# A change to a kernel

A Trainium2 kernel in raw Bass. Each change is traced through the code before it is run; then its result is given, and at the end why.

## The inputs

From the reference program:

~~~python
D_MODEL = 1024
BATCH = 1
SEQ = 2048
DEPTH = 1
D_MIX = D_MODEL
HEAD_DIM = 64
D_A = D_MIX // 4
D_B = D_MIX // 4
D_C = D_MIX // 4
D_D = D_MIX - D_A - D_B - D_C
H_B = D_B // HEAD_DIM
H_C = D_C // HEAD_DIM
CONF_KERNEL = 31
LRU_CONV = 4
LRU_C = 8.0
SHORT_CONV = 3
LORA_W = 32
LORA_A = 32
LORA_G = 64
C_COLS = 3 * D_C + LORA_W + LORA_A + LORA_G
P_IN = 2 * D_A + 2 * D_B + C_COLS + 3 * D_D
RWKV_GN_EPS = 64e-5
N_EXPERTS = 64
TOP_K = 8
N_GROUPS = 8
TOPK_GROUPS = 4
E_PER_GROUP = N_EXPERTS // N_GROUPS
D_EXPERT = 256
D_SHARED = 256
ROUTED_SCALE = 2.5
MOE_BLOCK = 128
ALPHA = (2.0 * DEPTH) ** 0.25
BETA = (8.0 * DEPTH) ** -0.25
LN_EPS = 1e-5
kernel_name = "hybrid_conv_lru_rwkv7_shortconv_moe_deepnorm"
~~~

The reference program's inputs, by name, type and shape:

~~~text
x: float32 [1, 2048, 1024]
c: float32 [1, 1024]
w_mod: float32 [1, 1024, 6144]
b_mod: float32 [1, 6144]
w_in: float32 [1, 1024, 2688]
w_out: float32 [1, 1024, 1024]
conv_a: float32 [1, 31, 256]
conv_a_bias: float32 [1, 256]
ln_a_g: float32 [1, 256]
ln_a_b: float32 [1, 256]
conv_b: float32 [1, 4, 256]
conv_b_bias: float32 [1, 256]
w_rg: float32 [1, 4, 64, 64]
b_rg: float32 [1, 256]
w_ig: float32 [1, 4, 64, 64]
b_ig: float32 [1, 256]
lru_lambda: float32 [1, 256]
mu_c: float32 [1, 896]
w0: float32 [1, 256]
w_w2: float32 [1, 32, 256]
a0: float32 [1, 256]
w_a2: float32 [1, 32, 256]
w_g2: float32 [1, 64, 256]
k_k: float32 [1, 256]
k_a: float32 [1, 256]
r_k: float32 [1, 4, 64]
gn_g: float32 [1, 256]
gn_b: float32 [1, 256]
conv_d: float32 [1, 3, 256]
ln1_g: float32 [1, 1024]
ln1_b: float32 [1, 1024]
w_router: float32 [1, 1024, 64]
e_bias: float32 [1, 64]
w13: float32 [1, 64, 1024, 512]
w2: float32 [1, 64, 256, 1024]
ws13: float32 [1, 1024, 512]
ws2: float32 [1, 256, 1024]
ln2_g: float32 [1, 1024]
ln2_b: float32 [1, 1024]
~~~

## The kernel

This version passes the check below. Parts that the changes do not touch are left out, as marked.

~~~python
from contextlib import ExitStack
import concourse.bass as bass
from concourse import mybir
P = 128
D = 1024
DC = D // P
SEQ = 2048
TB = 512
NTB = SEQ // TB
NCH = TB // P
NPROJ = 2688
NPT = NPROJ // P
GRP = 3
NGRP = NPT // GRP
HALO_A, HALO_B, HALO_D = 30, 3, 2
NE = 64
# ... lines 17 to 20 left out
CAP = SEQ
# ... lines 22 to 35 left out
CV = {}
for _n, _w in (("conv_a", 62), ("conv_a_bias", 2), ("ln_a_g", 2), ("ln_a_b", 2), ("conv_b", 8),
               ("conv_b_bias", 2), ("b_rg", 2), ("b_ig", 2), ("lru_lambda", 2), ("mu_c", 7), ("w0", 2),
               ("a0", 2), ("k_k", 2), ("k_a", 2), ("r_k", 2), ("gn_g", 2), ("gn_b", 2), ("conv_d", 6)):
    CV[_n] = sum(w for _, w in CV.values()), _w
NCV = sum(w for _, w in CV.values())
# ... lines 42 to 44 left out
        self.sem, self.n, self.part = sem, 0, (part, sem.name)
    def mark(self, key, by=1):
        self.n += by
        Count.seen[self.part, key] = self.n
        return by
# ... lines 50 to 54 left out
def build(nc, t):
    top = ExitStack()
    def dram(name, shape, dt=F32):
        return nc.dram_tensor(name, shape, dt, kind="Internal").ap()
    U2 = dram("u2_rows", (SEQ + P, D))
    X1 = dram("x1_rows", (SEQ, D))
    YACC = dram("y_acc", (SEQ + P, D))
    LISTS = dram("expert_lists", ((NE + 1) * CAP, 2), I32)
    names = ["pe_steps", "act_steps", "dve_steps", "pool_steps", "x_loaded", "w_even_loaded", "w_odd_loaded",
             "params_loaded", "rows0_loaded", "rows1_loaded", "shared_w_loaded", "u2_stored", "shared_stored",
             "x1_even_stored", "x1_odd_stored"]
    handles = [top.enter_context(nc.semaphore(n)) for n in names]
# ... lines 67 to 72 stand in the diff
        eng.wait_ge(c.sem, c.at(key))
    def stepper(eng, c):
        def do(ins, key=None, wait=True):
            ins.then_inc(c.sem, c.mark(key if key is not None else ("step", c.n)))
            if wait:
                eng.wait_ge(c.sem, c.n)
        return do
    def sb(stack, name, shape, dt=F32):
        return stack.enter_context(nc.sbuf_tensor(name, shape, dt))
    bank = [top.enter_context(nc.psum_tensor(f"bank{i}", [P, 512], F32)) for i in range(8)]
    ident = sb(top, "ident", [P, P])
    ones = sb(top, "ones", [P, P])
    maskf = sb(top, "maskf", [P, 512])
    cum_sel = sb(top, "cum_sel", [P, NE])
    g2p1 = sb(top, "g2p1", [P, D])
    epsc = sb(top, "epsc", [P, 4])
# ... lines 89 to 95 left out
    tok_id = mb("tok_id", [P, SEQ // P], I32)
    eye2 = mb("eye2", [P, 64])
    cv = mb("cv", [P, NCV])
    chalf = mb("chalf", [P, 2])
    ebias = mb("ebias", [P, NE])
    shcol = mb("shcol", [P, DC])
    sccol = mb("sccol", [P, DC])
    wout = mb("wout", [P, DC, D])
# ... lines 104 to 106 left out
    g1p1 = mb("g1p1", [P, D])
    sc2p1 = mb("sc2p1", [P, D])
    sh2r = mb("sh2r", [P, D])
    ln1g = mb("ln1g", [P, D])
    ln1b = mb("ln1b", [P, D])
    hid = mb("hid", [P, 2, HALO_A + TB])
# ... lines 113 to 118 left out
    pc = mb("pc", [P, 7, 1 + TB])
    pclast = mb("pclast", [P, 7])
    tmp = [mb(f"tmp{i}", [P, 2, TB]) for i in range(7)]
    factors = mb("factors", [P, 8 * TB])
    kr = factors[:, 0:4 * TB].rearrange("p (t c j n) -> p t c j n", t=2, c=NCH, j=2)
# ... lines 124 to 127 left out
    dsc = mb("dsc", [P, 2, NCH, 2])
    small = mb("small", [P, 64])
# ... lines 130 to 148 left out
    def cvc(name, i=0):
        o, w = CV[name]
        assert i < w
        return cv[:, o + i:o + i + 1]
    def flat(a):
        return a[:, :, :].rearrange("p a b -> p (a b)")
    PE, AC, DV, PO, XL, WE, WO, PL, R0, R1, SL, ST, SS, X0, X1S = stage("setup")
    MC = 6 * D // 512
    taken[0] = 0
    wm = [cut(DC, 512) for _ in range(2)]
    crep = cut(DC, P)
    taken[0] = 0
    ut = cut(DC, TB)
    wb = [cut(DC, GRP * P) for _ in range(2)]
    rows = [flat(kh), flat(bh), g1p1[:, :], sh2r[:, :], sc2p1[:, :], g2p1[:, :]]
    brow = [flat(x) for x in (*tmp[0:5], yd)]
    listpat = kr[0:NE + 1, :, :, :, :].rearrange("p a b c d -> p (a b c d)").bitcast(I32)
    with nc.Block() as block:
        @block.gpsimd
        def _(pool):
            do = stepper(pool, PO)
            for a, v in ((ones, 1.0), (ident, 0.0), (maskf, 1.0), (levm, 0.0), (blk1, 0.0), (scan_keep, 1.0), (wri, 0.0),
                         (hid, 0.0), (xb, 0.0), (pd, 0.0), (pc, 0.0), (hlast, 0.0), (state, 0.0), (cum_sel, 0.0), (eye2, 0.0)):
                do(pool.memset(a[tuple([slice(None)] * len(a.shape))], v), ("set", a.name), wait=False)
# ... lines 173 to 196 left out
            do(pool.iota(tok_id[:, :], pattern=[[P, SEQ // P]], base=0, channel_multiplier=1))
            do(pool.memset(tw[:, :, :], 0))
            do(pool.iota(slot[:, :], pattern=[[P, TOPK]], base=NE * CAP + P, channel_multiplier=1))
            lp = listpat.rearrange("p (b n c) -> p b n c", n=P, c=2)
            do(pool.memset(lp[:, :, :, 1], 0))
            do(pool.iota(lp[:, :, :, 0], pattern=[[0, CAP // P // 2], [1, P]], base=SEQ, channel_multiplier=0), "list")
        @block.sync
        def _(sp):
            sp.dma_start(small[:, 0:DC], t["c"].rearrange("a (p c) -> p (a c)", c=DC)).then_inc(XL.sem, 16)
            w = t["w_mod"].rearrange("(p c) n -> p c n", c=DC)
            for j in range(MC):
                if j >= 2:
# ... lines 209 to 236 stand in the diff
            for g, nme in enumerate(("w_rg", "w_ig")):
                for h in range(4):
                    o = 64 * (h % 2)
                    load(wri[o:o + 64, g, h // 2, o:o + 64], t[nme][h])
# ... lines 241 to 255 stand in the diff
            for j in range(MC):
                c = (WE, WO)[j % 2]
                need(pe, c, j)
                if j >= 4:
                    need(pe, DV, ("mod", j - 4))
# ... lines 261 to 286 stand in the diff
            do(dve.tensor_scalar(z, y, 2.0, None, ALU.add))
            do(dve.reciprocal(z, z))
            do(dve.tensor_tensor(z, z, y, ALU.mult))
            do(dve.tensor_tensor(z2, z, z, ALU.mult))
            do(dve.memset(acc, 1.0 / 19))
            for n in range(17, 0, -2):
                do(dve.tensor_tensor(acc, acc, z2, ALU.mult))
                do(dve.tensor_scalar(acc, acc, 1.0 / n, None, ALU.add))
            do(dve.tensor_tensor(acc, acc, z, ALU.mult))
# ... lines 296 to 301 stand in the diff
    gm = cut(8, 4 * P)
    em = cut(8, P)
    xi = cut(8, P)
    xt = cut(8, P)
# ... lines 306 to 312 left out
    ws2 = cut(2, D)
    xr = [cut(D) for _ in range(2)]
    x1 = [flat(tmp[0]), flat(tmp[1])]
    u2 = flat(tmp[5])
    u2t = flat(tmp[6]).rearrange("p (c n) -> p c n", c=DC)
    ysh = flat(tmp[2])
# ... lines 319 to 321 left out
    TAIL = list(range(7, NPT))
    EVEN = lambda n: WE if n % 2 == 0 else WO
    def write_entries(pool):
        for j in range(TOPK):
            pool.indirect_dma_start(out=LISTS[:, :], out_offset=bass.IndirectOffsetOnAxis(ap=slot[:, j:j + 1], axis=0),
                                    in_=tw[:, j, :], in_offset=None).then_inc(lists_written, 16)
    with nc.Fori(0, NTB) as it:
      with nc.Block() as block:
        @block.sync
        def _(sp):
# ... lines 332 to 338 left out
            sp.dma_start(ws13, t["ws13"].rearrange("(p c) n -> p c n", c=DC)).then_inc(SL.sem, 16)
            sp.dma_start(ws2, t["ws2"].rearrange("(p c) n -> p c n", c=2)).then_inc(SL.sem, 16)
            def load_rows(tt):
                c = (R0, R1)[tt % 2]
# ... lines 343 to 346 left out
            sp.dma_start(ut, t["xt"][:, :, bass.ds(following * TB, TB)]).then_inc(XL.sem, 16)
            sp.dma_start(wb[0], t["w_in"][:, 0]).then_inc(XL.sem, 16)
            for tt in range(NCH):
                need(sp, DV, ("x1", tt))
                sp.dma_start(X1[bass.ds(it * TB + tt * P, P), :], x1[tt % 2]).then_inc((X0, X1S)[tt % 2].sem, (X0, X1S)[tt % 2].mark(tt, 16))
                if tt + 2 < NCH:
                    load_rows(tt + 2)
                need(sp, DV, ("u2", tt))
                sp.dma_start(U2[bass.ds(it * TB + tt * P, P), :], u2).then_inc(ST.sem, ST.mark(("u2", tt), 16))
                need(sp, AC, ("ysh", tt))
                sp.dma_start(YACC[bass.ds(it * TB + tt * P, P), :], ysh).then_inc(SS.sem, SS.mark(tt, 16))
            sp.wait_ge(XL.sem, 32)
            sp.wait_ge(ST.sem, ST.n)
# ... lines 360 to 362 left out
            sp.drain()
        @block.tensor
        def _(pe):
            def mark(mm, key):
                mm.then_inc(PE.sem, PE.mark(key))
            for n in range(NPT):
# ... lines 369 to 373 left out
                for c in range(DC):
                    if n == 0:
                        need(pe, DV, ("ut", c))
                    mm = pe.matmul(bank[n % 4][:, :], wb[g % 2][:, c, (n % GRP) * P:(n % GRP + 1) * P], ut[:, c, :],
# ... lines 378 to 410 left out
            for w in range(2):
# ... lines 412 to 423 left out
                for n in range(8):
                    cc, h = n // 4, n % 4
                    ct, o, ch = h // 2, 64 * (h % 2), 2 * w + cc
                    cs = slice(ch * P, (ch + 1) * P)
# ... lines 428 to 438 left out
                need(pe, PO, ("em", w, 0))
# ... lines 440 to 444 left out
                for lv in range(1, len(LEVELS)):
                    need(pe, PO, ("em", w, lv))
# ... lines 447 to 452 left out
                    if w == 1 and lv in (1, 3):
# ... lines 454 to 457 left out
                        for ct in range(2):
                            mm = pe.matmul(bank[7][:, :], ones[:, :], ya[:, ct, :] if lv == 1 else tmp[3][:, ct, :],
                                           start=(ct == 0), stop=(ct == 1))
                        mark(mm, "lam" if lv == 1 else "lav")
                    for cc in range(2):
                        need(pe, AC, ("pm", w, lv, cc))
                        need(pe, DV, ("xt", w, lv - 1, cc))
                        if lv < len(LEVELS) - 1:
                            for h in range(4):
                                n = 4 * cc + h
                                mm = pe.matmul(bank[3 + cc][:, h * P:(h + 1) * P], xt[:, n, :], pm[:, n, :], start=True, stop=True)
                            mark(mm, ("q", w, lv, cc))
                        for h in range(4):
                            n = 4 * cc + h
                            mm = pe.matmul(bank[5 + cc][:, h * P:(h + 1) * P], pm[:, n, :], xt[:, n, :], start=True, stop=True)
                        mark(mm, ("qt", w, lv, cc))
                need(pe, AC, ("av", w))
                for cc in range(2):
                    need(pe, DV, ("xt", w, len(LEVELS) - 1, cc))
                    for h in range(4):
                        n = 4 * cc + h
                        mm = pe.matmul(bank[1 + cc][:, h * P:(h + 1) * P], xt[:, n, :], rb[:, n, :], start=True, stop=True)
# ... lines 480 to 511 left out
            def out_products(tt, n, ks, first=False, last=False):
                ts = slice(tt * P, (tt + 1) * P)
                mats = [ya[:, 0, ts], ya[:, 1, ts], yb[:, 0, ts], yb[:, 1, ts],
                        pc[:, 0, 1 + tt * P:1 + (tt + 1) * P], pc[:, 1, 1 + tt * P:1 + (tt + 1) * P], yd[:, 0, ts], yd[:, 1, ts]]
                for k in ks:
                    mm = pe.matmul(bank[n][:, :], mats[k], wout[:, k, n * 512:(n + 1) * 512],
                                   start=(first and k == ks[0]), stop=(last and k == ks[-1]))
                if last:
                    mark(mm, ("out", tt, n))
            OTHERS, RWKV = (0, 1, 2, 3, 6, 7), (4, 5)
            need(pe, AC, ("y", 1, 1))
            for ct in range(2):
                mark(pe.matmul(bank[2 + ct][:, :], blk1[:, :], tmp[0][:, ct, :], start=True, stop=True), ("gnm", ct))
# ... lines 525 to 537 stand in the diff
                need(pe, DV, ("sel", tt))
                pe.matmul(bank[7][:, 0:NE], maskf[:, 0:P], rt[:, 128:128 + NE], start=True, stop=False)
                mark(pe.matmul(bank[7][:, 0:NE], ones[:, :], cum_sel[:, :], start=False, stop=True), ("rank", tt))
# ... lines 541 to 546 stand in the diff
                    out_products(tt + 1, 1, range(DC), first=True, last=True)
                else:
                    rank(tt - 1)
                if tt:
# ... lines 551 to 563 left out
                if tt == 0:
                    pe.wait_ge(SL.sem, 32)
# ... lines 566 to 579 left out
            rank(NCH - 1)
        @block.scalar
        def _(act):
            do = stepper(act, AC)
            def evac(n):
                need(act, PE, ("proj", n))
                src = bank[n % 4][:, :]
                if n < 7:
                    do(act.activation(pc[:, n, 1:1 + TB], src, ACT.Copy), ("evac", n), wait=False)
                elif n in (7, 9):
                    do(act.activation(ya[:, (n - 7) // 2, :], src, ACT.Sigmoid), ("evac", n), wait=False)
                elif n in (11, 12):
                    do(act.activation(xb[:, n - 11, HALO_B:], src, ACT.Copy), ("evac", n), wait=False)
                elif n in (13, 14):
                    do(act.activation(yb[:, n - 13, :], src, ACT.Gelu_apprx_tanh), ("evac", n), wait=False)
                elif n in (15, 16):
                    do(act.activation(yd[:, n - 15, :], src, ACT.Copy), ("evac", n), wait=False)
                elif n in (17, 18):
                    do(act.activation(pd[:, n - 17, HALO_D:], src, ACT.Copy), ("evac", n), wait=False)
# ... lines 599 to 602 left out
            do(act.activation(tmp[5][32:64, 0, :], pc[32:64, 6, 1:1 + TB], ACT.Copy), wait=False)
            do(act.activation(tmp[5][64:128, 0, :], pc[64:128, 6, 1:1 + TB], ACT.Sigmoid), wait=False)
            do(act.activation(tmp[5][0:32, 0, :], pc[0:32, 6, 1:1 + TB], ACT.Tanh), "lt")
            evac(9)
            need(act, DV, ("xs", 5))
            for ct in range(2):
                need(act, PE, ("lw", ct))
                do(act.activation(tmp[0][:, ct, :], bank[4 + ct][:, :], ACT.Sigmoid, bias=cvc("w0", ct)), ("sig_w", ct), wait=False)
                need(act, PE, ("la", ct))
                do(act.activation(tmp[1][:, ct, :], bank[6 + ct][:, :], ACT.Sigmoid, bias=cvc("a0", ct)), ("sig_a", ct), wait=False)
# ... lines 613 to 615 left out
            v = lambda a: flat(a).rearrange("p (a b) -> p a b", b=P)
            krv = lambda j: kr[:, :, :, j, :].rearrange("p a b c -> p (a b) c")
            do(act.activation(krv(0), v(tmp[0]), ACT.Exp, scale=-EM05), "ex", wait=False)
            do(act.activation(krv(1), v(tmp[3]), ACT.Exp, scale=-EM05), "em", wait=False)
            dv = dsc[:, :, :, :].rearrange("p a b c -> p (a b) c")
            do(act.activation(dv[:, :, 0], v(tmp[2])[:, :, P // 2 - 1], ACT.Exp, scale=-EM05), wait=True)
            do(act.activation(dv[:, :, 1], v(tmp[3])[:, :, P - 1], ACT.Exp, scale=-EM05), "dsc", wait=False)
            do(act.activation(flat(tmp[2]), flat(tmp[3]), ACT.Exp, scale=EM05), "ep", wait=False)
# ... lines 624 to 630 left out
            for ct in range(2):
                need(act, PE, ("lg", ct))
                need(act, DV, "rp")
                do(act.activation(pc[:, ct, 1:1 + TB], bank[4 + ct][:, :], ACT.Copy), ("g", ct), wait=False)
            evac(17)
            evac(18)
            for ct in range(2):
                need(act, PE, ("gr", ct))
                do(act.activation(tmp[3][:, ct, :], bank[4 + ct][:, :], ACT.Sigmoid, bias=cvc("b_rg", ct)), ("gr", ct))
                need(act, PE, ("gi", ct))
                do(act.activation(tmp[4][:, ct, :], bank[6 + ct][:, :], ACT.Sigmoid, bias=cvc("b_ig", ct)), ("gi", ct), wait=False)
            for w in range(2):
                for cc in range(2):
                    need(act, PE, ("tok", w, cc))
                    do(act.activation(rb[:, 4 * cc:4 * cc + 4, 0:64], bank[2 * cc][:, 0:256].rearrange("p (h k) -> p h k", k=64),
                                      ACT.Copy), wait=False)
                    do(act.activation(tk[:, cc, 0, :], bank[2 * cc][:, 256:512], ACT.Copy), wait=False)
                    do(act.activation(tk[:, cc, 1:3, :].rearrange("p a b -> p (a b)"), bank[2 * cc + 1][:, :], ACT.Copy),
                       ("tok", w, cc), wait=False)
                need(act, PE, ("av", w))
                do(act.activation(rb[:, :, 64:128], bank[0][:, :].rearrange("p (n k) -> p n k", k=64), ACT.Copy), ("av", w), wait=False)
                if w == 0:
                    for ct in range(2):
                        do(act.activation(tmp[3][:, ct, :], tmp[3][:, ct, :], ACT.Tanh, scale=chalf[:, ct:ct + 1]), ("t", ct))
                    do(act.activation(flat(tmp[5]), flat(tmp[3]), ACT.Sqrt), "sqt", wait=False)
# ... lines 656 to 673 left out
                for cc in range(2):
                    need(act, PE, ("wg", w, cc))
                    do(act.activation(pm[:, 4 * cc:4 * cc + 4, :].rearrange("p a b -> p (a b)"), bank[1 + cc][:, :], ACT.Copy,
                                      scale=-1.0), ("wg", w, cc), wait=False)
                for cc in range(2):
                    ch = 2 * w + cc
                    need(act, PE, ("y", w, cc))
                    do(act.activation(tmp[0][:, :, ch * P:(ch + 1) * P], bank[6 + cc][:, 0:256].rearrange("p (c n) -> p c n", n=P),
                                      ACT.Copy), ("y", w, cc), wait=False)
# ... lines 683 to 685 left out
            for ct in range(2):
                need(act, PE, ("gnv", ct))
                do(act.activation(tmp[2][:, ct, :], bank[2 + ct][:, :], ACT.Sqrt, bias=epsc[:, 2:3], scale=1.0 / 64), ("gns", ct), wait=False)
            def std(tt):
                need(act, DV, ("var", tt))
                do(act.activation(small[:, 44:45], small[:, 41:42], ACT.Sqrt, bias=epsc[:, 0:1]), ("std", tt), wait=False)
            std(0)
            for tt in range(NCH):
# ... lines 694 to 704 left out
                do(act.activation(hs, bank[5][:, 0:256], ACT.Silu), ("silu", tt), wait=False)
                need(act, PE, ("hst", tt))
                do(act.activation(hst, bank[6][:, 0:256], ACT.Copy), ("hst", tt), wait=False)
# ... lines 708 to 710 left out
                for n in range(2):
                    do(act.activation(ysh[:, n * 512:(n + 1) * 512], bank[2 + n][:, :], ACT.Copy), ("ysh", tt), wait=False)
        @block.vector
        def _(dve):
# ... lines 715 to 717 left out
            for c in range(DC):
                do(dve.tensor_scalar(ut[:, c, :], ut[:, c, :], sccol[:, c:c + 1], shcol[:, c:c + 1], ALU.mult, ALU.add), ("ut", c), wait=False)
            for j in (6, 0, 2, 4):
# ... lines 721 to 726 left out
                do(dve.tensor_copy(pclast[:, j:j + m], pc[:, j:j + m, TB]), wait=False)
# ... lines 728 to 732 left out
            def gate_a(n):
                need(dve, PE, ("proj", n))
                need(dve, AC, ("evac", n - 1))
                do(dve.tensor_tensor(hid[:, (n - 8) // 2, HALO_A:], bank[n % 4][:, :], ya[:, (n - 8) // 2, :], ALU.mult), ("evac", n), wait=False)
# ... lines 737 to 749 left out
            def tap(count):
                for _ in range(count):
# ... lines 752 to 757 left out
                    if k == 30:
                        do(dve.tensor_scalar(a, x, cvc("conv_a", 2 * k + ct), cvc("conv_a_bias", ct), ALU.mult, ALU.add), wait=False)
# ... lines 760 to 774 left out
            do(dve.tensor_tensor(flat(bh), flat(tmp[4]), flat(tmp[2]), ALU.mult), wait=False)
# ... lines 776 to 784 left out
            for ct in range(2):
                need(dve, PE, ("bonus", ct))
                do(dve.tensor_tensor(tmp[1][:, ct, :], bank[6 + ct][:, :], pc[:, 4 + ct, 1:1 + TB], ALU.mult), "bonus", wait=False)
# ... lines 788 to 801 left out
            for ct in range(2):
                a = tmp[6][:, ct, :]
                do(dve.tensor_scalar(a, pd[:, ct, HALO_D:], cvc("conv_d", 4 + ct), None, ALU.mult))
                for k in range(2):
                    do(dve.scalar_tensor_tensor(out=a, in0=pd[:, ct, k:k + TB], scalar=cvc("conv_d", 2 * k + ct), in1=a,
                                                op0=ALU.mult, op1=ALU.add))
            do(dve.tensor_tensor(flat(yd), flat(yd), flat(tmp[6]), ALU.mult), "yd")
            tap(6)
            def between(w, lv):
                if (w, lv) == (0, 2):
                    need(dve, AC, ("t", 1))
                    do(dve.tensor_scalar(flat(tmp[6]), flat(tmp[3]), 1.0, None, ALU.add))
                    do(dve.reciprocal(tmp[6][:, 0, :], tmp[6][:, 0, :]), wait=False)
                if (w, lv) == (0, 3):
                    do(dve.reciprocal(tmp[6][:, 1, :], tmp[6][:, 1, :]), "recip", wait=False)
                if (w, lv) == (0, 4):
                    do(dve.tensor_tensor(flat(tmp[4]), flat(tmp[4]), flat(tmp[2]), ALU.mult), "gated", wait=False)
                    need(dve, AC, "sqt")
                    need(dve, DV, "recip")
                    do(dve.tensor_scalar(flat(tmp[3]), flat(tmp[6]), 2.0, -1.0, ALU.mult, ALU.add), "decay", wait=False)
                if (w, lv) == (0, 5):
                    do(dve.scalar_tensor_tensor(out=flat(tmp[5]), in0=flat(tmp[5]), scalar=2.0, in1=flat(tmp[6]), op0=ALU.mult, op1=ALU.mult))
                    need(dve, DV, "gated")
                    do(dve.tensor_tensor(flat(tmp[4]), flat(tmp[4]), flat(tmp[5]), ALU.mult), "input", wait=False)
# ... lines 826 to 837 left out
                if (w, lv) == (1, 3):
                    need(dve, AC, ("evac", 14))
                    do(dve.tensor_tensor(flat(yb), flat(yb), flat(tmp[2]), ALU.mult), "yb", wait=False)
                if (w, lv) == (1, 4):
                    need(dve, AC, "las")
                    do(dve.reciprocal(tmp[4][:, 0, :], tmp[4][:, 0, :]), "rlas", wait=False)
# ... lines 844 to 847 left out
            need(dve, PO, "zero")
            for w in range(2):
# ... lines 850 to 852 left out
                need(dve, PO, ("em", w, 0))
                idb = ident[:, :].unsqueeze(1).to_broadcast([P, 4, P])
                for cc in range(2):
                    q = slice(4 * cc, 4 * cc + 4)
                    do(dve.tensor_tensor(xt[:, q, :], idb, em[:, q, :], ALU.subtract), ("xt", w, 0, cc), wait=False)
# ... lines 858 to 860 left out
                for lv in range(1, len(LEVELS)):
                    between(w, lv)
                    for cc in range(2):
                        q = slice(4 * cc, 4 * cc + 4)
# ... lines 865 to 870 left out
                        need(dve, DV, ("xt", w, lv - 1, cc))
                        x = xt[:, q, :].rearrange("p a b -> p (a b)")
                        do(dve.tensor_tensor(x, x, bank[5 + cc][:, :], ALU.subtract), ("xt", w, lv, cc), wait=False)
# ... lines 874 to 890 left out
                    for ct in range(2):
                        do(dve.tensor_scalar(state[:, ct, :], bank[5][:, ct * 64:(ct + 1) * 64], dsc[:, ct, ch, 1:2], None, ALU.mult),
                           ("st", w, cc), wait=False)
            for ct in range(2):
# ... lines 895 to 909 stand in the diff
                if tt >= 2:
                    need(dve, (X0, X1S)[tt % 2], tt - 2)
                for n in range(2):
                    need(dve, PE, ("out", tt, n))
                    ns = slice(n * 512, (n + 1) * 512)
                    do(dve.tensor_tensor(x[:, ns], bank[n][:, :], g1p1[:, ns], ALU.mult), ("outev", tt), wait=(n == 1))
                do(dve.scalar_tensor_tensor(out=x, in0=xr[tt % 2], scalar=ALPHA, in1=x, op0=ALU.mult, op1=ALU.add), ("res", tt))
            def normalise(tt):
                x = x1[tt % 2]
                st = small[:, 46:58]
                mv = small[:, 40:42]
# ... lines 921 to 924 left out
                do(dve.reciprocal(small[:, 44:45], small[:, 44:45]))
                do(dve.tensor_scalar(x, x, mv[:, 0:1], small[:, 44:45], ALU.subtract, ALU.mult))
                do(dve.tensor_tensor(x, x, ln1g[:, :], ALU.mult))
                do(dve.tensor_tensor(x, x, ln1b[:, :], ALU.add), ("x1", tt))
                if tt:
                    need(dve, ST, ("u2", tt - 1))
                    need(dve, PE, ("u2t", tt - 1, 1))
                do(dve.tensor_tensor(u2, x, sc2p1[:, :], ALU.mult))
# ... lines 933 to 938 stand in the diff
                    normalise(tt + 1)
                need(dve, AC, ("silu", tt))
                do(dve.tensor_tensor(hs, hs, bank[5][:, 256:512], ALU.mult), ("hs", tt), wait=False)
                need(dve, AC, ("score", tt))
                sc, bi = rt[:, 0:64], rt[:, 64:128]
                sel, g8 = rt[:, 128:192], rt[:, 192:256]
                gs, top, rep, keep = rt[:, 256:268], rt[:, 268:276], rt[:, 276:288], rt[:, 288:296]
# ... lines 946 to 953 left out
                do(dve.max(top, gs))
                do(dve.match_replace(rep, top, gs, NEG))
# ... lines 956 to 965 left out
                oh = flat(tmp[4])[:, 0:512].rearrange("p (j e) -> p j e", e=NE)
                pr = flat(tmp[4])[:, 512:1024].rearrange("p (j e) -> p j e", e=NE)
# ... lines 968 to 971 left out
                do(dve.reciprocal(ssum, ssum))
                need(dve, PE, ("rank", tt))
                do(dve.scalar_tensor_tensor(out=slots, in0=iota_e[:, 0, :], scalar=float(CAP), in1=bank[7][:, 0:NE],
# ... lines 975 to 978 left out
                dve.wait_ge(lists_written, it * (16 * TOPK * NCH) + 16 * TOPK * (tt + 1))
# ... lines 980 to 982 left out
        def _(pool):
            do = stepper(pool, PO)
            write_entries(pool)
            need(pool, PE, ("proj", NPT - 1))
            need(pool, DV, ("ut", DC - 1))
            do(pool.memset(gm, 0.0), "zero")
            for w in range(2):
                need(pool, DV, ("gm", w, 7))
                for lv in range(len(LEVELS)):
                    if lv:
                        need(pool, PE, ("p", w, lv - 1, 1) if lv > 1 else ("q", w, 0, 1))
                    if lv == 1:
                        need(pool, DV, ("xt", w, 0, 1))
# ... lines 996 to 998 left out
            do(pool.tensor_copy(hid[:, :, 0:HALO_A], hid[:, :, TB:TB + HALO_A]), wait=False)
            do(pool.tensor_copy(xb[:, :, 0:HALO_B], xb[:, :, TB:TB + HALO_B]), wait=False)
            do(pool.tensor_copy(pd[:, :, 0:HALO_D], pd[:, :, TB:TB + HALO_D]), wait=False)
            do(pool.tensor_copy(pc[:, :, 0], pclast[:, :]), wait=False)
            for tt in range(NCH):
                need(pool, DV, ("routed", tt))
                do(pool.tensor_copy(tw[:, :, 0], tok_id[:, bass.ds(it * NCH + tt, 1)].to_broadcast([P, TOPK])))
                if tt + 1 < NCH:
                    write_entries(pool)
      nc.all_engine_barrier(sems_to_clear=span)
    with nc.Block() as block:
        @block.gpsimd
        def _(pool):
            write_entries(pool)
            pool.wait_ge(lists_written, 16 * TOPK * (NTB * NCH + 1))
            pool.drain()
    mix.close()
    PE, AC, DV, PO, XL, WE, WO, PL, R0, R1, SL, ST, SS, X0, X1S = stage("tables")
# ... lines 1017 to 1032 left out
    r = [sb(small_t, f"row{i}", [1, NTAB]) for i in range(6)]
# ... lines 1034 to 1038 left out
    lists_read = top.enter_context(nc.semaphore("lists_read"))
# ... lines 1040 to 1042 left out
            def mark(mm, key):
                mm.then_inc(PE.sem, PE.mark(key))
# ... lines 1045 to 1098 left out
            do(dve.tensor_scalar(r[1][:, :], r[1][:, :], float(NE * CAP // P), None, ALU.min), "row")
# ... lines 1100 to 1137 left out
    def sem(name):
        return top.enter_context(nc.semaphore(name))
# ... lines 1140 to 1166 left out
    with nc.Block() as block:
        @block.sync
        def _(sp):
# ... lines 1170 to 1193 left out
            sp.drain()
# ... lines 1195 to 1257 left out
        def _(act):
            act.sem_inc(yo_a, 1)
            n = act.value_load(used[0:1, 0:1], min_val=1, max_val=NBLK)
            def split13(par, pieces):
                w = DC // PIECES
                for k in pieces:
                    act.activation(w13p[0][:, bass.ds(par * DC + k * w, w), :].rearrange("p a n -> p (a n)"),
                                   raw13[:, bass.ds(par, 1), k * w * 512:(k + 1) * w * 512].rearrange("p a n -> p (a n)"),
                                   ACT.Copy).then_inc(w13_high, 1)
            def split2(par):
                for k in range(2):
                    act.activation(w2p[0][:, bass.ds(par * 2 + k, 1), :].rearrange("p a n -> p (a n)"),
                                   raw2[:, bass.ds(par, 1), k * D:(k + 1) * D].rearrange("p a n -> p (a n)"),
                                   ACT.Copy).then_inc(w2_high, 1)
            def copy_x(b, q):
                for h in range(2):
                    act.wait_ge(x_turned, b * 2 + 1 + h)
                    act.activation(xt_p[q][0][:, 4 * h:4 * h + 4, :].rearrange("p a b -> p (a b)"), bank[h][:, :],
                                   ACT.Copy).then_inc(xt_high, 1)
# ... lines 1277 to 1284 left out
            def gate(b, q):
                act.wait_ge(h_ready, b + 2)
                act.activation(hm[q][:, :], bank[2 + q][:, 0:DE], ACT.Silu).then_inc(gate_ready, 1)
# ... lines 1288 to 1299 left out
            with act.Fori(0, NPAIR) as i:
                with act.If(n > i * 2):
                    for s in range(2):
                        b, q = i * 2 + s + 1, 1 - s
                        act.wait_ge(h_turned, b)
                        act.activation(ht_p[s][0][:, :], bank[HB[s]][:, 0:DE], ACT.Copy).then_inc(ht_high, 1)
# ... lines 1306 to 1311 left out
                        act.activation(yo[s][:, 512:1024], bank[6][:, :], ACT.Copy,
                                       scale=list_w[:, bass.ds(b - 1, 1)]).then_inc(yo_a, 1)
# ... lines 1314 to 1375 left out
        def _(pool):
# ... lines 1377 to 1381 left out
            def places(dst, b):
                pool.tensor_copy(dst[:, 1:2], list_tok[:, bass.ds(b, 1)]).then_inc(idx_ready, 1)
                pool.wait_ge(idx_ready, 1)
            def gather(q):
                pool.tensor_tensor(gidx[q][:, 0:1], gidx[q][:, 1:2], zero[:, :], ALU.add).then_inc(idx_ready, 1)
                pool.wait_ge(idx_ready, 2)
                pool.indirect_dma_start(out=xg[q][:, :], out_offset=None, in_=U2[:, :],
# ... lines 1389 to 1396 left out
            with pool.Fori(0, NPAIR) as i:
                with pool.If(n > i * 2):
                    for q in range(2):
# ... lines 1400 to 1409 left out
                        pool.indirect_dma_start(out=YACC[:, :], out_offset=bass.IndirectOffsetOnAxis(ap=sidx[q][:, 0:1], axis=0),
# ... lines 1411 to 1422 left out
    NT = SEQ // P
    NB4 = 4
    xa = sb(fin, "xa", [P, NB4, D])
    yy = sb(fin, "yy", [P, NB4, D])
    ln2g = sb(fin, "ln2g", [P, D])
    ln2b = sb(fin, "ln2b", [P, D])
    fs = sb(fin, "fs", [P, NB4, 18])
    ln_loaded = sem("ln_loaded")
# ... lines 1431 to 1437 left out
    rows_out = [sem(f"rows_out{q}") for q in range(NB4)]
    own = sem("final_steps")
    with nc.Block() as block:
        def tile_rows(b):
# ... lines 1442 to 1454 stand in the diff
                sp.dma_start(t["out"][tile_rows(b), :], xa[:, q, :]).then_inc(rows_out[q], 16)
                if isinstance(i, int) and (b == 0 or b + NB4 > NT):
                    return
                before = (q - 1) % NB4
                sp.wait_ge(rows_out[before], (i if q == 0 else i + 1) * 16)
                load(b + NB4 - 1, before)
# ... lines 1461 to 1469 left out
            sp.drain()
        @block.scalar
        def _(act):
            with act.Fori(0, NT // NB4) as i:
                for q in range(NB4):
# ... lines 1475 to 1478 left out
                    act.activation(xa[:, q, :], xa[:, q, :], ACT.Identity, bias=fs[:, q, 16:17],
                                   scale=fs[:, q, 15:16]).then_inc(tile_normed, 1)
        @block.gpsimd
        def _(pool):
            pool.wait_ge(ln_loaded, 32)
            with pool.Fori(0, NT // NB4) as i:
                for q in range(NB4):
                    pool.wait_ge(tile_normed, i * NB4 + q + 1)
                    pool.tensor_tensor(yy[:, q, :], xa[:, q, :], ln2g[:, :], ALU.mult).then_inc(tile_scaled, 1)
                    pool.wait_ge(tile_scaled, i * NB4 + q + 1)
                    pool.tensor_tensor(xa[:, q, :], yy[:, q, :], ln2b[:, :], ALU.add).then_inc(tile_done, 1)
        @block.vector
        def _(dve):
            with dve.Fori(0, NT // NB4) as i:
                for q in range(NB4):
# ... lines 1494 to 1497 left out
                    def do(ins, wait=True):
                        ins.then_inc(own, 1)
                        n[0] += 1
                        if wait:
                            dve.wait_ge(own, n[0])
# ... lines 1503 to 1509 left out
                    do(dve.reciprocal(rs, sd))
# ... lines 1511 to 1514 left out
    top.close()
_CHANNEL = [n for n in CV]
_TILES = [8, 9, 10, 11, 12, 13, 14, 2, 0, 3, 1, 4, 5, 6, 7, 15, 16, 17, 18, 19, 20]
def kernel(**inputs):
# ... lines 1519 to 1523 left out
    arrays = {
        "x": x["x"][0],
        "xt": x["x"][0].T.reshape(P, DC, SEQ),
        "c": x["c"],
        "w_in": x["w_in"][0].reshape(P, DC, NPT, P)[:, :, _TILES].reshape(P, DC, NGRP, GRP * P).transpose(0, 2, 1, 3),
        "chan": _np.concatenate([x[n][0].reshape(-1, P) for n in _CHANNEL]).T,
        "lora": _np.concatenate([x[n][0] for n in ("w_w2", "w_a2", "w_g2")]),
    }
    for n in ("w_mod", "w_out", "w_rg", "w_ig", "w_router", "w13", "w2", "ws13", "ws2"):
        arrays[n] = x[n][0]
    for n in ("b_mod", "e_bias", "ln1_g", "ln1_b", "ln2_g", "ln2_b"):
        arrays[n] = x[n]
    arrays = {f"in_{k}": _np.ascontiguousarray(v) for k, v in arrays.items()}
    for Count.final in (False, True):
        nc = _bacc.Bacc("TRN2", target_bir_lowering=False, num_devices=1)
        t = {k[3:]: nc.dram_tensor(k, a.shape, _mybir.dt.from_np(a.dtype), kind="ExternalInput").ap() for k, a in arrays.items()}
        t["out"] = nc.dram_tensor("out_rows", (SEQ, D), F32, kind="ExternalOutput").ap()
# ... lines 1541 to 1543 left out
~~~

## The check

Each version is built for the chip and then run in the instruction-level simulator with its race detector on. The run must end, and the outputs must be finite and agree with the reference within bounds. A version can fail by a data race, a semaphore race, a deadlock, NaN or inf, wrong values, a read of memory that it has not written, or a refusal by the build. The simulator fills memory that was never written with NaN and refuses most reads of bytes that still belong to an earlier tile. The race detector takes semaphore waits and drains, with what follows from them, as order. Queue order serves between TensorE's matmuls and transposes, except in the row-tile case below; on another engine it does not order a compute instruction's write after an earlier compute instruction's read, whatever the distance. It also counts as data races, when nothing orders them, two engines on one PSUM bank and 32-partition quadrant, reads included; two matmuls from different row tiles of one tiling mode into one bank and quadrant; and two Pool instructions in which different Q7 cores both read or both write the same 16 partitions, the cores being counted from each operand's start partition. A wait on an engine's compute instruction covers its earlier compute instructions. Most reads of SBUF or PSUM bytes last written under another tensor's name are refused, padding included.

## Change 1, to the kernel above

~~~diff
--- before.py
+++ after.py
@@ -67,6 +67,7 @@
     span = range(min(h.num for h in handles), max(h.num for h in handles) + 1)
     assert len(span) == len(handles)
     lists_written = top.enter_context(nc.semaphore("lists_written"))
+    wout_loaded = top.enter_context(nc.semaphore("wout_loaded"))
     def stage(tag):
         return [Count(h, tag) for h in handles]
     def need(eng, c, key):
@@ -209,28 +210,40 @@
                     need(sp, PE, ("mod", j - 2))
                 c = (WE, WO)[j % 2]
                 sp.dma_start(wm[j % 2], w[:, :, j * 512:(j + 1) * 512]).then_inc(c.sem, c.mark(j, 16))
+                if j == MC // 2:
+                    need(sp, PO, "list")
+                    lv = LISTS.rearrange("(e h n) c -> e h (n c)", h=2, n=CAP // 2)
+                    for h in range(2):
+                        sp.dma_start(lv[:, h, :], listpat).then_inc(ST.sem, 16)
+                    z = flat(hid)[:, 0:D]
+                    sp.dma_start(U2[SEQ:SEQ + P, :], z).then_inc(ST.sem, 16)
+                    sp.dma_start(YACC[SEQ:SEQ + P, :], z).then_inc(ST.sem, 16)
+            need(sp, PE, ("mod", MC - 2))
+            sp.dma_start(ut, t["xt"][:, :, 0:TB]).then_inc(SL.sem, 16)
             need(sp, PE, ("mod", MC - 1))
-            sp.dma_start(ut, t["xt"][:, :, 0:TB]).then_inc(SL.sem, 16)
             sp.dma_start(wb[0], t["w_in"][:, 0]).then_inc(SL.sem, 16)
-            need(sp, PO, "list")
-            lv = LISTS.rearrange("(e h n) c -> e h (n c)", h=2, n=CAP // 2)
-            for h in range(2):
-                sp.dma_start(lv[:, h, :], listpat).then_inc(ST.sem, 16)
-            z = flat(hid)[:, 0:D]
-            sp.dma_start(U2[SEQ:SEQ + P, :], z).then_inc(ST.sem, 16)
-            sp.dma_start(YACC[SEQ:SEQ + P, :], z).then_inc(ST.sem, 16)
             sp.wait_ge(ST.sem, 64)
             sp.wait_ge(SL.sem, 32)
             sp.drain()
         @block.scalar
         def _(act):
             do = stepper(act, AC)
+            act.wait_ge(XL.sem, 16)
+            do(act.activation(small[:, 8:8 + DC], small[:, 0:DC], ACT.Silu))
+            need(act, PO, ("set", "ones"))
+            for k in range(DC):
+                do(act.activation(crep[:, k, :], ones[:, :], ACT.Copy, scale=small[:, 8 + k:9 + k]), ("crep", k), wait=False)
+            for r in range(6):
+                act.dma_start(brow[r], t["b_mod"][0, r * D:(r + 1) * D].partition_broadcast(P)).then_inc(R0.sem, 16)
+            act.dma_start(cv[:, :], t["chan"]).then_inc(R1.sem, 16)
+            act.wait_ge(R1.sem, 16)
+            o = CV["lru_lambda"][0]
+            do(act.activation(small[:, 16:18], cv[:, o:o + 2], ACT.Abs))
+            do(act.activation(small[:, 16:18], small[:, 16:18], ACT.Exp, scale=-1.0), "ylam")
             def load(dst, src):
-                act.dma_start(dst, src).then_inc(PL.sem, PL.mark("all", 16))
-            load(cv[:, :], t["chan"])
-            for r in range(6):
-                load(brow[r], t["b_mod"][0, r * D:(r + 1) * D].partition_broadcast(P))
-            load(wout[:, :, :], t["w_out"].rearrange("(t p) n -> p t n", p=P))
+                act.dma_start(dst, src).then_inc(PL.sem, 16)
+                PL.mark("all", 16)
+            need(act, PE, ("mod", 3))
             load(wrt[:, :, :], t["w_router"].rearrange("(p c) n -> p c n", c=DC))
             load(lora[:, :], t["lora"])
             need(act, PO, ("set", "wri"))
@@ -241,15 +254,10 @@
             load(ln1g[:, :], t["ln1_g"][0, :].partition_broadcast(P))
             load(ln1b[:, :], t["ln1_b"][0, :].partition_broadcast(P))
             load(ebias[:, :], t["e_bias"][0, :].partition_broadcast(P))
-            act.wait_ge(XL.sem, 16)
-            do(act.activation(small[:, 8:8 + DC], small[:, 0:DC], ACT.Silu))
-            need(act, PO, ("set", "ones"))
-            for k in range(DC):
-                do(act.activation(crep[:, k, :], ones[:, :], ACT.Copy, scale=small[:, 8 + k:9 + k]), ("crep", k))
+            need(act, PE, ("mod", MC - 2))
+            act.dma_start(wout[:, :, :], t["w_out"].rearrange("(t p) n -> p t n", p=P)).then_inc(wout_loaded, 16)
             act.wait_ge(PL.sem, PL.n)
-            o = CV["lru_lambda"][0]
-            do(act.activation(small[:, 16:18], cv[:, o:o + 2], ACT.Abs))
-            do(act.activation(small[:, 16:18], small[:, 16:18], ACT.Exp, scale=-1.0), "ylam")
+            act.drain()
         @block.tensor
         def _(pe):
             need(pe, AC, ("crep", DC - 1))
@@ -261,26 +269,16 @@
                 for k in range(DC):
                     mm = pe.matmul(bank[j % 4][:, :], crep[:, k, :], wm[j % 2][:, k, :], start=(k == 0), stop=(k == DC - 1))
                 mm.then_inc(PE.sem, PE.mark(("mod", j)))
-            need(pe, DV, ("row", 1))
-            for r in range(2):
-                v = rows[r][0:1, :].rearrange("p (n c) -> p n c", c=DC)
-                for k in range(DC):
-                    mm = pe.matmul(bank[5][:, r * DC + k:r * DC + k + 1], v[:, :, k], ones[0:1, 0:1], start=True, stop=True)
-            mm.then_inc(PE.sem, PE.mark("cols"))
+                if j == 6:
+                    need(pe, DV, ("row", 1))
+                    for r in range(2):
+                        v = rows[r][0:1, :].rearrange("p (n c) -> p n c", c=DC)
+                        for k in range(DC):
+                            mm = pe.matmul(bank[5][:, r * DC + k:r * DC + k + 1], v[:, :, k], ones[0:1, 0:1], start=True, stop=True)
+                    mm.then_inc(PE.sem, PE.mark("cols"))
         @block.vector
         def _(dve):
             do = stepper(dve, DV)
-            need(dve, PL, "all")
-            for j in range(MC):
-                r, o = j // 2, (j % 2) * 512
-                need(dve, PE, ("mod", j))
-                do(dve.tensor_tensor(rows[r][:, o:o + 512], bank[j % 4][:, :], brow[r][:, o:o + 512], ALU.add), ("mod", j))
-                if j % 2:
-                    if r in (1, 2, 4, 5):
-                        do(dve.tensor_scalar(rows[r], rows[r], 1.0, None, ALU.add), ("row", r))
-            need(dve, PE, "cols")
-            do(dve.tensor_copy(shcol[:, :], bank[5][:, 0:DC]))
-            do(dve.tensor_copy(sccol[:, :], bank[5][:, DC:2 * DC]))
             need(dve, AC, "ylam")
             y, z, z2, acc = (small[:, 16 + 2 * i:18 + 2 * i] for i in range(4))
             o = CV["lru_lambda"][0]
@@ -296,6 +294,17 @@
             do(dve.tensor_scalar(z, cv[:, o:o + 2], -1.0, 0.0, ALU.mult, ALU.max))
             do(dve.scalar_tensor_tensor(out=acc, in0=acc, scalar=2.0, in1=z, op0=ALU.mult, op1=ALU.add))
             do(dve.tensor_scalar(chalf[:, :], acc, 4.0, None, ALU.mult))
+            dve.wait_ge(R0.sem, 6 * 16)
+            for j in range(MC):
+                r, o = j // 2, (j % 2) * 512
+                need(dve, PE, ("mod", j))
+                do(dve.tensor_tensor(rows[r][:, o:o + 512], bank[j % 4][:, :], brow[r][:, o:o + 512], ALU.add), ("mod", j))
+                if j % 2:
+                    if r in (1, 2, 4, 5):
+                        do(dve.tensor_scalar(rows[r], rows[r], 1.0, None, ALU.add), ("row", r))
+            need(dve, PE, "cols")
+            do(dve.tensor_copy(shcol[:, :], bank[5][:, 0:DC]))
+            do(dve.tensor_copy(sccol[:, :], bank[5][:, DC:2 * DC]))
     nc.all_engine_barrier(sems_to_clear=span)
     PE, AC, DV, PO, XL, WE, WO, PL, R0, R1, SL, ST, SS, X0, X1S = stage("mix")
     taken[0] = 0
@@ -525,13 +534,14 @@
             need(pe, AC, "ya")
             need(pe, DV, "yb")
             need(pe, DV, "yd")
+            pe.wait_ge(wout_loaded, 16)
             out_products(0, 0, OTHERS, first=True)
             need(pe, AC, "gnsq")
             for ct in range(2):
                 need(pe, DV, ("gnd", ct))
                 mark(pe.matmul(bank[2 + ct][:, :], blk1[:, :], tmp[2][:, ct, :], start=True, stop=True), ("gnv", ct))
             out_products(0, 1, OTHERS, first=True)
-            need(pe, DV, "yc")
+            need(pe, DV, ("yc", 0))
             for n in range(2):
                 out_products(0, n, RWKV, last=True)
             def rank(tt):
@@ -541,6 +551,8 @@
             for tt in range(NCH):
                 if tt + 1 < NCH:
                     need(pe, DV, ("outev", tt))
+                    if tt + 1 == NCH // 2:
+                        need(pe, DV, ("yc", 1))
                     out_products(tt + 1, 0, range(DC), first=True, last=True)
                     if tt:
                         rank(tt - 1)
@@ -895,15 +907,18 @@
                 need(dve, PE, ("gnm", ct))
                 x = tmp[0][:, ct, :]
                 do(dve.scalar_tensor_tensor(out=x, in0=bank[2 + ct][:, :], scalar=-1.0 / 64, in1=x, op0=ALU.mult, op1=ALU.add), ("gnd", ct))
-            for ct in range(2):
-                need(dve, AC, ("gns", ct))
-                x, s = tmp[0][:, ct, :], tmp[2][:, ct, :]
-                do(dve.reciprocal(s, s))
-                do(dve.tensor_tensor(x, x, s, ALU.mult))
-                do(dve.tensor_scalar(x, x, cvc("gn_g", ct), cvc("gn_b", ct), ALU.mult, ALU.add))
-                do(dve.tensor_tensor(x, x, tmp[1][:, ct, :], ALU.add))
-                g = pc[:, ct, 1:1 + TB]
-                do(dve.tensor_tensor(g, g, x, ALU.mult), "yc")
+            def group_norm(half):
+                tokens = slice(half * (TB // 2), (half + 1) * (TB // 2))
+                x, r = tmp[0][:, :, tokens], tmp[2][:, :, tokens]
+                do(dve.reciprocal(r, r))
+                do(dve.tensor_tensor(x, x, r, ALU.mult))
+                for ct in range(2):
+                    do(dve.tensor_scalar(x[:, ct, :], x[:, ct, :], cvc("gn_g", ct), cvc("gn_b", ct), ALU.mult, ALU.add), wait=(ct == 1))
+                do(dve.tensor_tensor(x, x, tmp[1][:, :, tokens], ALU.add))
+                g = pc[:, 0:2, 1 + half * (TB // 2):1 + (half + 1) * (TB // 2)]
+                do(dve.tensor_tensor(g, g, x, ALU.mult), ("yc", half))
+            need(dve, AC, ("gns", 1))
+            group_norm(0)
             def residual(tt):
                 x = x1[tt % 2]
                 need(dve, R0 if tt % 2 == 0 else R1, tt)
@@ -933,6 +948,7 @@
                 do(dve.tensor_tensor(u2, u2, sh2r[:, :], ALU.add), ("u2", tt))
             residual(0)
             normalise(0)
+            group_norm(1)
             for tt in range(NCH):
                 if tt + 1 < NCH:
                     residual(tt + 1)
@@ -1442,13 +1458,14 @@
             return bass.ds(b * P, P)
         @block.sync
         def _(sp):
-            sp.dma_start(ln2g[:, :], t["ln2_g"][0, :].partition_broadcast(P)).then_inc(ln_loaded, 16)
-            sp.dma_start(ln2b[:, :], t["ln2_b"][0, :].partition_broadcast(P)).then_inc(ln_loaded, 16)
             def load(b, q):
                 sp.dma_start(xa[:, q, :], X1[tile_rows(b), :]).then_inc(rows_in[q], 16)
                 sp.dma_start(yy[:, q, :], YACC[tile_rows(b), :]).then_inc(rows_in[q], 16)
             for q in range(NB4):
                 load(q, q)
+                if q == 0:
+                    sp.dma_start(ln2g[:, :], t["ln2_g"][0, :].partition_broadcast(P)).then_inc(ln_loaded, 16)
+                    sp.dma_start(ln2b[:, :], t["ln2_b"][0, :].partition_broadcast(P)).then_inc(ln_loaded, 16)
             def finish(i, q):
                 b = i * NB4 + q
                 sp.wait_ge(tile_done, b + 1)
~~~

### Trace

1. Hunks in order.
   - A new semaphore `wout_loaded`, outside `span`.
   - Setup sync: the list, U2 and YACC pad stores move to after j == 6. `ut` loads after ("mod", 10) and `wb[0]` after ("mod", 11).
   - Setup scalar: silu and `crep` come first, then `brow` on R0, `cv` on R1, `ylam`, the PL loads after ("mod", 3), `wout` on its own semaphore, and a drain.
   - Setup tensor: the "cols" matmuls into bank 5 move inside the loop at j == 6.
   - Setup vector: the lambda chain precedes the mod loop, which now waits on R0 at 96.
   - Mix tensor: a wait on `wout_loaded`, then ("yc", 0), and ("yc", 1) before token tile 2.
   - Mix vector: group norm is split into token halves over `tmp[0]`, `tmp[2]`, `tmp[1]` and `pc`. Half 1 runs after `normalise(0)`.
   - Final stage: `ln2g` and `ln2b` load after the first row tile.

2. Does the early `ut` load overwrite live weights? `taken[0] = 0` resets the arena. `wm[0]` is DC x 512 = 4096 elements and `ut` is DC x TB = 4096, so `ut` covers exactly `wm[0]`. MC = 12 and the last even j is 10, so `need(sp, PE, ("mod", MC - 2))` covers its last reader. `wb[0]` lies over `wm[1]`, last read at j = 11, and keeps its wait on ("mod", MC - 1).

3. The moved list stores: `need(sp, PO, "list")` stands before them. The pool's memset of `hid` is earlier on that engine, and a wait on an engine's compute instruction covers its earlier compute instructions. The ST increments are 2 + 1 + 1 DMAs of 16 = 64, matching `sp.wait_ge(ST.sem, 64)`. The pool waits on nothing visible from sync, so the j = 6 wait closes no cycle in the printed lines.

4. Setup scalar. `small[:, 8:16]` is written by a `do` that waits, and then read as the `crep` scale. The `crep` writes go unwaited, but PE needs ("crep", 7), which covers all eight. `cv` is waited for by `act.wait_ge(R1.sem, 16)` before Abs reads it. DVE reads `cv` after "ylam", which follows that wait. R0 receives six increments of 16 = 96, the value DVE waits for. R1 and R0 have no other printed setup user. PL increments are still marked in `load`, and `PL.n` is waited for at the end. What DVE lost is `need(dve, PL, "all")`; its operands `brow` and `cv` are now reached through R0 and "ylam".

5. Can the setup stall? PE at j = 4 needs ("mod", 0) from DVE; DVE needs "ylam" and R0, neither of which depends on PE. The load wait for ("mod", 3) comes after both in ACT order. At j = 6 PE needs ("row", 1), which DVE issues after ("mod", 3). PE has already marked mod 0 to 3, so there is no cycle.

6. "cols" in the loop writes bank 5 while mod products use `bank[j % 4]`, banks 0 to 3. DVE reads bank 5 after `need(dve, PE, "cols")`, and no later setup matmul writes bank 5. ("row", 1) also covers row 0, finished at ("mod", 1). No conflict.

7. `wout` across the barrier: `wout_loaded` is not in `span`, so it is not cleared and stays at 16. `pe.wait_ge(wout_loaded, 16)` stands before the first `out_products`. The DMA guidance of the Trainium skill (DMA: Bandwidth & Descriptors) says that only the full increment shows all the data landed; a single DMA gives exactly 16. Later trips find it satisfied.

8. Group norm half 0. `need(dve, AC, ("gns", 1))` covers ct 0 too. Shapes: `x` and `r` are [128, 2, 256], and `g` is `pc[:, 0:2, 1:257]`. Each dependent pair waits; the two tensor_scalar operations touch different ct, and the second waits. Tiles 0 and 1 read pc columns 1..256, half 0. Tile 2 reads 257..384; at tt = 1, tt + 1 == 2 and PE needs ("yc", 1). DVE issues that before its tt loop, with no wait on tile 2, so PE cannot stall on it.

9. Half 1 comes after `residual(0)` and `normalise(0)`. What do these write? `x1 = [flat(tmp[0]), flat(tmp[1])]`, so `x1[0]` is all 1024 elements per partition of `tmp[0]`. `residual(0)` writes `x[:, ns]` for n = 0 and 1: elements 0..511 and 512..1023, that is `tmp[0][:, 0, :]` and `tmp[0][:, 1, :]`. The half-1 input of group norm, `tmp[0][:, :, 256:512]`, lies at flat elements 256..511 and 768..1023, so it is gone. `group_norm(1)` then reads normalised layer-norm rows in place of the centred RWKV output.

10. Does half 1 also write those bytes? Yes: `dve.tensor_tensor(x, x, r, ALU.mult)` has `x = tmp[0][:, :, tokens]` as output, as do the tensor_scalar and the add. Meanwhile sync does `need(sp, DV, ("x1", tt))` at tt = 0 and then `sp.dma_start(X1[...], x1[tt % 2])`, a read of all of `tmp[0]`. ("x1", 0) is marked by the last in-place `ln1b` add of `normalise(0)`, before `group_norm(1)`.

11. Is there any wait between that store's read and the DVE write? In `normalise(0)`, `if tt:` is false, so there is no ST or PE wait. The `do` steps of `group_norm(1)` wait only on DVE's own counter. The store's semaphore X0 is first consulted in `residual(2)`, through `if tt >= 2: need(dve, (X0, X1S)[tt % 2], tt - 2)`. That comes later. The DMA read and the DVE write of `tmp[0]` are therefore unordered, on every schedule and every trip.

12. Other half-1 operands: `tmp[1]` is still the bonus, since `residual(1)` comes after. `tmp[2]` is `ysh`, written by ACT for tile 0 only behind the shared-expert chain, whose `hs` from DVE follows `group_norm(1)`. No further fault shows there.

13. Final stage: `ln_loaded` still gets 32 and Pool still waits for 32. The per-slot `rows_in[q]` counts do not change.

14. Weighing. The setup rearrangement holds. Half 1 of group norm both reads a destroyed `tmp[0]` (wrong values in tokens 256..511 of each block, plus a damaged first residual tile) and overwrites `x1[0]` while its store to X1 may be reading it. The race needs no particular timing and is met during the first trip, before any output is compared. The forecast is a data race, with wrong values behind it.

Verdict before the run: it fails with a data race (chance of passing: 2 in 100).

### Result

The version failed with a data race.

~~~text
RaceCondition: Single-core race (core 0)
WRITE(tmp0) without proper synchronization with prior op READ(tmp0) that updates x1_even_stored to 16, but this WRITE only waited on x1_even_stored >= 0. The prior op is SDMA packets on HWDGE queue of SP (qSPDynamicHW) engines 0,1,2,3,4,5,6,7,8,9,10,11,12,13,14,15 (#31 on engine 0).
Prior Instruction I-569 :  SP DMACopy wait:S[dve_steps]>=254 out=[dt.float32@x1_rows_set:R[SP_tmp_548][[1024, 128], [1, 1024]], R64[SP_bcreg1_lo:SP_bcreg1_hi]] in=[dt.float32@tmp0_set:[[1024, 128], [1, 1024]], R64[SP_bcreg1_lo:SP_bcreg1_hi]] queue=qSPDynamicHW mode=Copy oob_is_err=True cce_op=AluOpType.bypass single_packet=False ant_dge_precooked=True  update:S[x1_even_stored]+=16
Current Instruction I-2537 : DVE TensorTensor wait:S[dve_steps]>=257 out=[dt.float32@tmp0_set+256:[[1024, 128], [512, 2], [1, 256]]] in=[dt.float32@tmp0_set+256:[[1024, 128], [512, 2], [1, 256]], dt.float32@tmp2_set+256:[[1024, 128], [512, 2], [1, 256]]] op=AluOpType.mult  update:S[dve_steps]++1
~~~

## Trying a fix

Steps 9 to 11 found it: I-569 is the `x1[0]` store after step 254, and I-2537 is the multiply of `group_norm(1)` after step 257. Half 1 must finish with `tmp[0]` before `residual(0)` reuses it, which cures the race and the lost input together.

~~~diff
--- before.py
+++ after.py
@@ -920,4 +920,5 @@
             need(dve, AC, ("gns", 1))
             group_norm(0)
+            group_norm(1)
             def residual(tt):
                 x = x1[tt % 2]
@@ -949,5 +950,4 @@
             residual(0)
             normalise(0)
-            group_norm(1)
             for tt in range(NCH):
                 if tt + 1 < NCH:
~~~

Half 1 now reads the centred `tmp[0]` and ends with a waited step before `residual(0)` writes there. PE still starts tile 0's RWKV products on ("yc", 0), and the reads of `pc` columns 1 to 256 by tiles 0 and 1 miss the columns that half 1 writes. Needing ("yc", 1) before tile 2 closes no cycle. The setup already ran past the barrier; the remaining risk is the moved final loads or a fault in the left-out lines. Chance of passing: 90 in 100.

The patched version passed the check.

The pass confirms that running both halves before `residual(0)` removes the race, with values inside the bounds; the patched version was not run on a chip. The patch cures the fault. It gives up the deferral of half 1 past `normalise(0)`, but keeps the split and PE's start of tile 0's RWKV products on ("yc", 0). The setup, `wout_loaded` and final-load hunks passed only together with the rest, so none is proven alone.

## Why change 1 failed

The deciding rule comes from the check: a semaphore wait, with what follows from it, orders a DVE write after a DMA's read. Before the change, every group-norm step on `tmp[0]` ended in a waited `do` ahead of `residual(0)`, so no store of `x1[0]` was yet issued in that trip.

A chip would be harmed too (not run). Whatever the store's timing, program order makes half 1 work on layer-norm rows, and a late store could also save altered rows.

The trace in hindsight. The forecast was right. Steps 9 to 11 decided it and hold: the alias through `x1`, the late in-place write of `tmp[0]`, and the missing wait on X0 before `residual(2)`. Step 9's second fault, the overwritten centred values, is absent from the patched version, where both halves precede `residual(0)`. Its pass showed no fault in the reordered setup, `wout_loaded` or the final loads, in the simulator and in that combination. Steps 3 and 12 rest partly on left-out lines: Pool's other setup instructions, and the shared-expert chain that leads to `ysh`.

To carry over. When part of a computation is moved later past code that reuses its buffer under another name, expand the aliases. Then check that its inputs are still intact and that each new write waits for any DMA store still reading those bytes.
